# A change to a kernel

A Trainium2 kernel in raw Bass. Each change is traced through the code before it is run; then its result is given, and at the end why.

## The inputs

From the reference program:

~~~python
D_MODEL = 1024
BATCH = 1
SEQ = 256
DEPTH = 1
DEC_BATCH = 8
DEC_SEQ = 8
PAST_LEN = 2048
PAGE_SIZE = 128
N_META = 16
RET_HEADS = 4
RET_DK = D_MODEL // RET_HEADS
RET_DV = 2 * RET_DK
RET_CHUNK = 128
CONV_CH = D_MODEL
CONV_WIDTH = 31
N_EXPERTS = 16
N_GROUPS = 4
EXPERTS_PER_GROUP = N_EXPERTS // N_GROUPS
TOP_K = 2
D_EXPERT = D_MODEL
ROPE_BASE = 10000.0
LN_EPS = 1e-5
N_Q = RET_HEADS * RET_DK
N_K = RET_HEADS * RET_DK
N_V = RET_HEADS * RET_DV
N_G = RET_HEADS * RET_DV
N_GLU = 2 * CONV_CH
N_MERGE = 2 * D_MODEL
N_IN = N_Q + N_K + N_V + N_G + N_GLU + N_MERGE
SPLITS = (N_Q, N_Q + N_K, N_Q + N_K + N_V, N_Q + N_K + N_V + N_G,
          N_Q + N_K + N_V + N_G + CONV_CH, N_Q + N_K + N_V + N_G + N_GLU,
          N_Q + N_K + N_V + N_G + N_GLU + D_MODEL)
kernel_name = "retention_conformer_conv_grouped_moe_deepnorm_step"
_drawn_inputs = setup_inputs
def setup_inputs(seed: int = 0) -> dict:
    key = jax.random.key(seed)
    ks = jax.random.split(key, 24)
    f32 = jnp.float32
    beta = (8.0 * DEPTH) ** -0.25
    nrm = lambda k_, shp: jax.random.normal(k_, shp, dtype=f32)
    col_scale = jnp.ones((N_IN,), f32).at[N_Q + N_K:N_Q + N_K + N_V].set(beta)
    return {
        "x_prompt": nrm(ks[0], (BATCH, SEQ, D_MODEL)),
        "x_sample": nrm(ks[1], (DEC_BATCH, DEC_SEQ, D_MODEL)),
        "state_ret": 0.1 * nrm(ks[2], (DEPTH, DEC_BATCH, RET_HEADS, RET_DK, RET_DV)),
        "state_conv": 0.5 * nrm(ks[3], (DEPTH, DEC_BATCH, CONV_WIDTH - 1, CONV_CH)),
        "meta_tokens": nrm(ks[4], (N_META, D_MODEL)),
        "w_in": nrm(ks[5], (DEPTH, D_MODEL, N_IN)) * (D_MODEL ** -0.5) * col_scale,
        "b_in": 0.02 * nrm(ks[6], (DEPTH, N_IN)),
        "w_ret_o": nrm(ks[7], (DEPTH, N_V, D_MODEL)) * (N_V ** -0.5) * beta,
        "conv_w": nrm(ks[8], (DEPTH, CONV_WIDTH, CONV_CH)) * (CONV_WIDTH ** -0.5),
        "conv_b": 0.02 * nrm(ks[9], (DEPTH, CONV_CH)),
        "conv_ln_g": 1.0 + 0.02 * nrm(ks[10], (DEPTH, CONV_CH)),
        "conv_ln_b": 0.02 * nrm(ks[11], (DEPTH, CONV_CH)),
        "w_conv_o": nrm(ks[12], (DEPTH, CONV_CH, D_MODEL)) * (CONV_CH ** -0.5) * beta,
        "b_conv_o": 0.02 * nrm(ks[13], (DEPTH, D_MODEL)),
        "w_out": nrm(ks[14], (DEPTH, D_MODEL, D_MODEL)) * (D_MODEL ** -0.5) * beta,
        "ln1_g": 1.0 + 0.02 * nrm(ks[15], (DEPTH, D_MODEL)),
        "ln1_b": 0.02 * nrm(ks[16], (DEPTH, D_MODEL)),
        "ln2_g": 1.0 + 0.02 * nrm(ks[17], (DEPTH, D_MODEL)),
        "ln2_b": 0.02 * nrm(ks[18], (DEPTH, D_MODEL)),
        "w_router": nrm(ks[19], (D_MODEL, N_EXPERTS)) * (D_MODEL ** -0.5),
        "b_router": 0.01 * nrm(ks[20], (N_EXPERTS,)),
        "w_gate": nrm(ks[21], (DEPTH, N_EXPERTS, D_MODEL, D_EXPERT)) * (D_MODEL ** -0.5),
        "w_up": nrm(ks[22], (DEPTH, N_EXPERTS, D_MODEL, D_EXPERT)) * (D_MODEL ** -0.5),
        "w_down": nrm(ks[23], (DEPTH, N_EXPERTS, D_EXPERT, D_MODEL)) * (D_EXPERT ** -0.5) * beta,
    }
def setup_inputs(seed=0):
    import zlib
    import numpy as np
    out = dict(_drawn_inputs(seed))
    spreads = {}
    factors = {'conv_ln_g': 4.014,
     'conv_ln_b': 8.0,
     'b_conv_o': 3.886,
     'ln2_g': 8.191,
     'ln2_b': 8.308,
     'b_router': 2.851}
    for name, (base, spread) in spreads.items():
        noise = np.random.default_rng([zlib.crc32(name.encode()), seed]).standard_normal(out[name].shape)
        drawn = base * np.exp(spread * noise) if base else spread * noise
        out[name] = __import__('jax').numpy.asarray(drawn.astype(out[name].dtype))
    for name, factor in factors.items():
        out[name] = (out[name] * factor).astype(out[name].dtype)
    return out
~~~

## The kernel

This version passes the check below. Parts that the changes do not touch are left out, as marked.

~~~python
import numpy as np
import concourse.bass as bass
from concourse import mybir
from contextlib import ExitStack
D = 1024
KT = D // 128
H = 4
DK, DV = 256, 512
NB, NI = 8, 8
NS = NB * NI
NM, SEQ = 16, 256
NP = NM + SEQ
T = NS + NP
# ... lines 14 to 21 stand in the diff
EPS = 1e-5
ALPHA = 2.0 ** 0.25
OFF = dict(q=0, k=D, v=2 * D, g=4 * D, ua=6 * D, ub=7 * D, mr=8 * D, mc=9 * D)
ATT_W = [T - i * TT for i in range(NT)]
ATT_AT = [0, ATT_W[0], ATT_W[0] + ATT_W[1]]
HQ, HKP, HKS, HGAM, HS = 0, NS, NS + NT, NS + NT + NB, NS + NT + NB + 1
# ... lines 28 to 35 left out
VUB, VUA, VG, VCB, VCW = 0, 2, 4, 8, 10
NV = VCW + 2 * CW
# ... lines 38 to 51 stand in the diff
    dec = np.zeros((H, TT, sum(ATT_W)), f)
    tab = np.zeros((128, TBW), f)
    def put(name, a):
        tab[:a.shape[0], TB[name][0]:TB[name][1]] = a
    put("cos", np.cos(ang))
    put("sin", np.sin(ang))
    put("ident", np.eye(128))
    put("mean", np.full((128, 128), 1.0 / D))
    put("before", np.triu(np.ones((TT, TT)), 1))
    put("ones", np.ones((TT, TT)))
    heads = np.zeros((128, H, HS))
    for h in range(H):
        lg = log_g[h]
        full = np.where(ok, np.exp(np.maximum(diff, 0) * lg) * scale, 0.0)
        for i in range(NT):
            dec[h, :, ATT_AT[i]:ATT_AT[i] + ATT_W[i]] = full[i * TT:(i + 1) * TT, i * TT:]
# ... lines 68 to 75 stand in the diff
class Stage:
    def __init__(self, before, names, times=1):
# ... lines 78 to 80 left out
        turn = list(before.turn) if before else [0, 0]
        self.at, self.bank, self.local = {}, {}, {}
        self.per = [0] * 8
# ... lines 84 to 101 left out
    def used(self, name, it=0):
        b = self.bank[name]
        return it * self.per[b] + (self.uses0[b] + self.local[name])
# ... lines 105 to 118 left out
def program(nc, x_prompt, x_sample, state_ret, state_conv, meta_tokens, w_in, b_in, w_ret_o, conv_w, conv_b,
# ... lines 120 to 125 left out
    ds = bass.ds
    W2 = TT * 2
    ctx = ExitStack()
    with ctx:
        base = [(nc.sbuf_base + 31) // 32 * 32]
        high = [0]
        def sb(name, shape, dt=f32):
            size = 4 * int(np.prod(shape[1:]))
            t = nc.alloc_sbuf_tensor_at(name, shape, dt, offset=base[0])
            base[0] += (size + 31) // 32 * 32
            high[0] = max(high[0], base[0])
            return t
        def sem(name):
            return ctx.enter_context(nc.semaphore(name))
# ... lines 140 to 151 left out
        cT = sb("cT", [128, KT, T])
        retT = sb("retT", [128, KT, T])
        phase = base[0]
# ... lines 155 to 160 stand in the diff
        hs = sb("hs", [128, HS])
        sub = sb("sub", [128, 2, T])
        qr = sb("qr", [128, 2, T])
        kr = sb("kr", [128, 2, T])
        rt = sb("rt", [128, 4, T])
# ... lines 166 to 182 stand in the diff
        ps_out = sb("ps_out", [128, 2, DV])
        u_tok = sb("u_tok", [NS, 256])
        up_tok = sb("up_tok", [CW - 1, 256])
# ... lines 186 to 189 left out
        x_in = sb("x_in", [TT, NT, D])
# ... lines 191 to 195 left out
        x_tok = sb("x_tok", [TT, NT, D])
# ... lines 197 to 219 left out
        most = sb("most", [TT, 2])
# ... lines 221 to 256 left out
        bank = [ctx.enter_context(nc.psum_tensor(f"bank{i}", [128, 512], f32)) for i in range(8)]
        ident = tab[:, TB["ident"][0]:TB["ident"][1]]
        PRE = Stage(None, [f"Pxt{i}" for i in range(6)] + ["Pvec", "Pbqk", "Pvec2"])
# ... lines 260 to 266 stand in the diff
        GATE1 = Stage(MEAN, ["Fmc0", "Fmc1", "Fmr0", "Fmr1"])
# ... lines 268 to 293 left out
        group_done = sem("group_done")
        evac = [sem(f"evac{i}") for i in range(8)]
# ... lines 296 to 299 left out
        s_tab, s_x, s_rows, s_xhi = sem("s_tab"), sem("s_x"), sem("s_rows"), sem("s_xhi")
# ... lines 301 to 307 stand in the diff
        kds_ready, v_ready, vhi_ready, vlo_ready = (sem(n) for n in ("kds_ready", "v_ready", "vhi_ready", "vlo_ready"))
        conv_done = sem("conv_done")
        rv_ready, rstd_done = sem("rv_ready"), sem("rstd_done")
        dve_step = sem("dve_step")
# ... lines 312 to 315 left out
        s_xres, s_ln, s_ln2, s_wrt = sem("s_xres"), sem("s_ln"), sem("s_ln2"), sem("s_wrt")
# ... lines 317 to 335 left out
        nc_ok = ctx.enter_context(nc.allow_non_contiguous_dma("small vectors and slices of rows"))
        block = ctx.enter_context(nc.Block())
        def F_view(t, slot):
# ... lines 339 to 346 stand in the diff
            sp.sem_inc(mlo_ready, MLEAD)
# ... lines 348 to 356 stand in the diff
            def unit(units, u, it, parts, view=F_view):
                c = units.idx(u, it)
                at_least(sp, lo_ready, c - 1 + LEAD)
                alone(sp, waits_met)
                slot = u % 2
                for a, b, src in parts:
                    sp.dma_start(view(raw, slot)[:, :, a:b], src).then_inc(raw_full[slot], 16)
# ... lines 364 to 381 left out
            def pair_unit(v, it):
# ... lines 383 to 389 left out
                src = w[0][ds(e, 1)].rearrange("e (t p) n -> p (e t) n", p=128)
# ... lines 391 to 405 left out
            with sp.Else():
                for i in range(MR):
                    sp.wait_ge(mraw_full[i], 16)
                with sp.Fori(0, NE) as e:
                    for u in range(12):
                        c = U_MOE.idx(u, e)
                        sp.wait_ge(mlo_ready, c + (MLEAD + 1 - DR))
                        alone(sp, waits_met)
                        slot_ = u % DR
                        if u < 8:
                            src = (w_gate, w_up)[u % 2][0][ds(e, 1)].rearrange("e (t p) n -> p (e t) n", p=128)
                            sp.dma_start(F_view(mraw, slot_), src[:, :, 256 * (u // 2):256 * (u // 2) + 256]).then_inc(mraw_full[slot_], 16)
                        else:
                            n, half = divmod(u - 8, 2)
                            src = w_down[0][ds(e, 1)].rearrange("e (t p) n -> p (e t) n", p=128)
                            sp.dma_start(T_view(mraw, slot_), src[:, 4 * half:4 * half + 4, 512 * n:512 * n + 512]).then_inc(mraw_full[slot_], 16)
            sp.wait_ge(moe_done, 1)
            sp.dma_start(ln2_bc[:, 0, :], ln2_g.to_broadcast([TT, D])).then_inc(s_ln2, 16)
            sp.dma_start(ln2_bc[:, 1, :], ln2_b.to_broadcast([TT, D])).then_inc(s_ln2, 16)
            for t in range(NT):
                if t < NT - 1:
                    sp.wait_ge(y_ready, t + 1)
# ... lines 428 to 440 stand in the diff
                pool.dma_start(dst, src).then_inc(s_rows, 16)
            b_v = b_in[0].rearrange("(a p) -> a p", p=128)
            hj = lambda off, j: b_in[0, off:off + H * j * 128].rearrange("(h j p) -> j h p", h=H, j=j)
            rows(vrows[VUB:VUB + 2, :, :], hj(OFF["ub"], 2))
            rows(vrows[VUA:VUA + 2, :, :], hj(OFF["ua"], 2))
            rows(vrows[VG:VG + 4, :, :], hj(OFF["g"], 4))
            rows(vrows[VCB:VCB + 2, :, :], conv_b[0].rearrange("(h j p) -> j h p", h=H, j=2))
# ... lines 448 to 459 left out
            pool.wait_ge(group_done, PRE.done("vec2"))
# ... lines 461 to 469 left out
            for h in range(H):
# ... lines 471 to 493 left out
                pool.dma_start(new_conv_prompt[0, 0, :, ds(h * 256, 256)], up_tok[:, :]).then_inc(u_stored, 16)
# ... lines 495 to 498 left out
                for i in range(3):
                    pool.wait_ge(group_done, HEAD.done(f"g{i}", h))
# ... lines 501 to 505 left out
                pool.wait_ge(evac[HEAD.bank["ps1"]], HEAD.used("ps1", h) + 1)
# ... lines 507 to 513 left out
                pool.wait_ge(u_stored, h * (16 * (NB + 1)) + 16 * (NB + 1))
                if h == H - 1:
                    for b in range(NB):
                        pool.wait_ge(st_out[b], 16 * H)
# ... lines 518 to 526 stand in the diff
            pool.dma_start(ln_bc[:, 0, :], ln1_g.to_broadcast([TT, D])).then_inc(s_ln, 16)
            pool.dma_start(ln_bc[:, 1, :], ln1_b.to_broadcast([TT, D])).then_inc(s_ln, 16)
            pool.dma_start(new_conv_sample[0, :, 0:CW - 1 - NI, :], state_conv[0, :, NI:CW - 1, :]).then_inc(moved_up, 16)
            pool.wait_ge(group_done, WOUT.done("w12"))
# ... lines 531 to 538 left out
            with pool.If(pool.value_load(most_i[0:1, 0:1], min_val=0, max_val=T) <= CAP):
# ... lines 540 to 547 left out
                def stored(stage, p, it):
                    n = f"d{p}1"
                    pool.wait_ge(evac[stage.bank[n]], stage.used(n, it) + 1)
# ... lines 551 to 573 left out
        def _(pe):
            def group(stage, name, it, mms, begin=True, m=128, n=512):
                for out, a, b, s, e in mms:
                    i = pe.matmul(out, a, b, start=s, stop=e)
                i.then_inc(group_done, 1)
            def room(stage, name, it):
                at_least(pe, evac[stage.bank[name]], stage.used(name, it))
# ... lines 581 to 669 left out
            def dense_path():
                pe.wait_ge(x1lo_ready, 6)
                with pe.Fori(0, NE) as e:
                    for u in range(12):
                        pe.wait_ge(mlo_ready, U_MOE.idx(u, e) + (1 + MLEAD))
                        s = u % MH
                        if u < 8:
                            for m in range(2):
                                f_group(MOE, f"{'gu'[u % 2]}{2 * (u // 2) + m}", e, F_view(mhi, s), F_view(mlo, s), slice(m * 128, (m + 1) * 128), x1T_hi, x1T_lo)
                        else:
                            n, half = divmod(u - 8, 2)
                            if u == 8:
# ... lines 682 to 688 stand in the diff
                    b = bank[PRE.bank[n]]
                    turn(PRE, n, 0, [(b[:, i * TT:(i + 1) * TT], x_in[:, t, (4 * j + i) * 128:(4 * j + i + 1) * 128], TT) for i in range(4)])
# ... lines 691 to 697 left out
            for n in [f"xt{i}" for i in range(6)]:
                pe.wait_ge(evac[PRE.bank[n]], PRE.used(n) + 1)
            for h in range(H):
                for u, name in enumerate(("ub", "ua", "q", "k")):
# ... lines 702 to 707 left out
                    wh, wl = F_view(hi, u % 2), F_view(lo, u % 2)
                    for m in range(2):
                        cols = slice(m * 128, (m + 1) * 128) if u < 2 else slice(m, 256, 2)
                        f_group(HEAD, f"{name}{m}", h, wh, wl, cols, xT_hi, xT_lo)
                for c in range(2):
                    pe.wait_ge(evac[HEAD.bank[f"ua{c}"]], HEAD.used(f"ua{c}", h) + 1)
                b = bank[HEAD.bank["uS"]]
                turn(HEAD, "uS", h, [(b[0:NS, c * 128:(c + 1) * 128], us[:, c, :], 128) for c in range(2)])
                b = bank[HEAD.bank["uP"]]
                turn(HEAD, "uP", h, [(b[0:CW - 1, c * 128:(c + 1) * 128], E[:, c, EXT - CW + 1:EXT], 128) for c in range(2)])
# ... lines 718 to 721 left out
                for g, tiles in enumerate(((0, 1), (2,))):
# ... lines 723 to 739 left out
                for t in range(NT):
                    pe.wait_ge(evac[HEAD.bank[f"v{t}"]], HEAD.used(f"v{t}", h) + 1)
                    pe.wait_ge(evac[HEAD.bank[f"att{t}"]], HEAD.used(f"att{t}", h) + 1)
                for t in range(NT):
# ... lines 744 to 748 left out
                    if t == 0:
                        for a, l, r, s, e in mms:
                            pe.matmul(a, l, r, start=s, stop=e)
# ... lines 752 to 761 stand in the diff
                pe.wait_ge(vlo_ready, h + 1)
# ... lines 763 to 775 stand in the diff
                    turn(HEAD, f"oT{t}", h, [(b[:, j * TT:(j + 1) * TT], o_tok[:, t, j * 128:(j + 1) * 128], TT) for j in range(4)])
                for p in range(2):
                    name = f"ps{p}"
                    room(HEAD, name, h)
                    group(HEAD, name, h, [(bank[HEAD.bank[name]][:, :], kdp[:, t, p * 128:(p + 1) * 128], v_tok[:, t, :], t == 0, t == NT - 1) for t in range(NT)])
# ... lines 781 to 793 left out
            pe.wait_ge(evac[HEAD.bank["wr7"]], HEAD.used("wr7", H - 1) + 1)
# ... lines 795 to 841 left out
        def split_hi(act, units, stage, u, it, R, RH, src, dst, full, ready, used=0):
# ... lines 843 to 852 left out
        def took(stage, name, it=0):
            return evac[stage.bank[name]], stage.used(name, it) + 1
        @block.scalar
        def _(act):
# ... lines 857 to 860 left out
            def full(stage, name, it=0):
                act.wait_ge(group_done, stage.done(name, it))
                return bank[stage.bank[name]], evac[stage.bank[name]]
            for i in range(6):
                b, e = full(PRE, f"xt{i}")
                t, j = divmod(i, 2)
                act.activation(xT_hi[:, 4 * j:4 * j + 4, t * TT:(t + 1) * TT], b[:, 0:4 * TT].rearrange("p (k n) -> p k n", k=4), ACT.Copy).then_inc(s_xhi, 1)
            b, e = full(PRE, "vec")
            act.activation(vec[:, :, 0:NV], b[:, 0:H * NV].rearrange("p (h n) -> p h n", h=H), ACT.Copy).then_inc(e, 1)
# ... lines 870 to 875 left out
            act.activation(vec2[:, :], b[:, 0:40], ACT.Copy).then_inc(e, 1)
            act.wait_ge(raw_full[0], 16)
            act.activation(hi[:, 0, :], raw[:, 0, :], ACT.Copy).then_inc(hi_ready, 1)
            for h in range(H):
                S(U_HEAD, HEAD, 1, h)
                act.wait_ge(hv_ready, h * 2 + 2)
                for c in range(2):
                    b, e = full(HEAD, f"ub{c}", h)
                    act.activation(sub[:, c, :], b[:, 0:T], ACT.Sigmoid, bias=hv[:, VUB + c:VUB + c + 1]).then_inc(e, 1)
                S(U_HEAD, HEAD, 2, h)
# ... lines 886 to 892 stand in the diff
                b, e = full(HEAD, "uS", h)
                act.activation(u_tok[:, :], b[0:NS, 0:256], ACT.Copy).then_inc(e, 1)
                b, e = full(HEAD, "uP", h)
                act.activation(up_tok[:, :], b[0:CW - 1, 0:256], ACT.Copy).then_inc(e, 1)
                S(U_HEAD, HEAD, 6, h)
                S(U_HEAD, HEAD, 7, h)
# ... lines 899 to 905 stand in the diff
                act.activation(kdp[:, 2, :], b[0:TT, 0:256], ACT.Copy, scale=hs[0:TT, HKP + 2:HKP + 3]).then_inc(e, 1)
                act.wait_ge(v_ready, h + 1)
                act.activation(v_hi[:, :], v_tok[:, 0, :], ACT.Copy).then_inc(vhi_ready, 1)
                act.wait_ge(rope_ready, h * 4 + 4)
                for j in range(2):
                    for m in range(2 * j, 2 * j + 2):
                        b, e = full(HEAD, f"g{m}", h)
                        act.activation(rt[:, m, :], b[:, 0:T], ACT.Silu, bias=hv[:, VG + m:VG + m + 1]).then_inc(e, 1)
# ... lines 914 to 917 left out
                for t in range(NT):
                    act.wait_ge(*took(HEAD, f"oT{t}", h))
                    act.activation(sg_hi[:, :, t * TT:(t + 1) * TT], sg_f[:, :, :], ACT.Copy).then_inc(sghi_ready, 1)
                for p in range(2):
                    b, e = full(HEAD, f"ps{p}", h)
                    act.activation(ps_out[:, p, :], b[:, :], ACT.Copy).then_inc(e, 1)
                S(U_HEAD, HEAD, 10, h)
            S(U_GATE, GATE, 1, 0)
            def normalised():
                act.wait_ge(rv_ready, NORMS + 1)
                act.activation(rstd_c[:, :], rstd_c[:, :], ACT.Sqrt).then_inc(rstd_done, 1)
                for k in range(KT):
                    act.wait_ge(cn_ready, k + 1)
                    act.activation(cT[:, k, :], cT[:, k, :], ACT.Silu, scale=vec2[:, V2["lng"] + k:V2["lng"] + k + 1],
                                   bias=vec2[:, V2["lnb"] + k:V2["lnb"] + k + 1]).then_inc(csilu_ready, 1)
# ... lines 933 to 1011 left out
            with act.Else():
# ... lines 1013 to 1017 left out
                with act.Fori(0, NE) as e_:
                    for u in range(14):
# ... lines 1020 to 1029 left out
                        else:
                            for m in range(2):
                                act.wait_ge(*took(MOE, f"u{2 * j + m}", e_))
                            act.activation(h_hi[:, 2 * j:2 * j + 2, :], h_f[:, :, :], ACT.Copy).then_inc(hhi_ready, 1)
# ... lines 1034 to 1037 left out
        def _(dve):
            step = {"base": 0, "it": 0, "n": 0, "local": 0, "sem": dve_step}
            def count(ins):
                ins.then_inc(step["sem"], 1)
                step["local"] += 1
                return step["it"] * step["n"] + (step["base"] + step["local"])
            def link(ins):
                dve.wait_ge(step["sem"], count(ins))
            def turns(it, n):
                step.update(base=step["base"] + step["local"], it=it, n=n, local=0)
            def turns_end(times):
                assert step["local"] == step["n"], step
                step.update(base=step["base"] + step["n"] * times, it=0, n=0, local=0)
# ... lines 1051 to 1053 left out
                split_lo(dve, U_MOE, u, it, DR, MH, mraw, mhi, mlo, mhi_ready, mlo_ready)
            def full(stage, name, it=0):
# ... lines 1056 to 1065 stand in the diff
                a = (slice(None), slice(4 * j, 4 * j + 4), slice(t * TT, (t + 1) * TT))
                dve.wait_ge(s_xhi, i + 1)
                dve.tensor_tensor(xT_lo[a], b[:, 0:4 * TT].rearrange("p (k n) -> p k n", k=4), xT_hi[a].bitcast(f32), ALU.subtract).then_inc(e, 1)
            dve.wait_ge(s_tab, 16)
# ... lines 1070 to 1091 stand in the diff
                dve.tensor_copy(hs[:, :], tab[:, ds(h * HS + TB["heads"][0], HS)]).then_inc(hv_ready, 1)
                dve.wait_ge(hv_ready, h * 2 + 2)
                for u in (1, 2):
                    L(U_HEAD, u, h)
                for c in range(2):
# ... lines 1097 to 1106 stand in the diff
                    for m, (f0, f1) in enumerate(((cos, sin), (sin, cos))):
                        b, e = full(HEAD, f"{name}{m}", h)
                        bias = hv[:, VQK + 2 * n + m:VQK + 2 * n + m + 1]
                        dve.scalar_tensor_tensor(rt[:, 2 * m, :], b[:, 0:T], bias, f0, ALU.add, ALU.mult)
                        dve.scalar_tensor_tensor(rt[:, 2 * m + 1, :], b[:, 0:T], bias, f1, ALU.add, ALU.mult).then_inc(e, 1)
                    for m in range(2):
                        dve.wait_ge(*took(HEAD, f"{name}{m}", h))
                    dve.tensor_tensor(r[:, 0, :], rt[:, 0, :], rt[:, 2, :], ALU.subtract).then_inc(rope_ready, 1)
                    dve.tensor_tensor(r[:, 1, :], rt[:, 1, :], rt[:, 3, :], ALU.add).then_inc(rope_ready, 1)
# ... lines 1116 to 1127 stand in the diff
                for t in range(NT):
                    b, e = full(HEAD, f"v{t}", h)
                    dve.tensor_tensor(v_tok[:, t, :], b[0:TT, :], vb[:, :], ALU.add).then_inc(e, 1)
                dve.wait_ge(*took(HEAD, "v0", h))
                dve.sem_inc(v_ready, 1)
                conv(0, h, 12, 18)
# ... lines 1134 to 1140 stand in the diff
                dve.wait_ge(dec_full, h * 16 + 16)
                def decayed(t):
                    b, e = full(HEAD, f"att{t}", h)
                    a = slice(ATT_AT[t], ATT_AT[t] + ATT_W[t])
                    dve.tensor_tensor(att[:, a], b[0:TT, 0:ATT_W[t]], dec[:, a], ALU.mult).then_inc(e, 1)
# ... lines 1146 to 1148 left out
                dve.tensor_tensor(v_lo[:, :], v_tok[:, 0, :], v_hi[:, :].bitcast(f32), ALU.subtract).then_inc(vlo_ready, 1)
# ... lines 1150 to 1155 left out
                for n, ts in enumerate(((0, 1), (2,))):
# ... lines 1157 to 1161 left out
                    tt = slice(ts[0], ts[-1] + 1)
                    link(dve.tensor_scalar(rs[:, 0, tt], mv[:, tt, 1], EPS, None, ALU.add))
                    dve.reciprocal(rs[:, 0, tt], rs[:, 0, tt]).then_inc(rv_ready, 1)
                    dve.wait_ge(rstd_done, h * 2 + (n + 1))
# ... lines 1166 to 1175 stand in the diff
                    cols = slice(t * TT, (t + 1) * TT)
                    b, e = full(HEAD, f"oT{t}", h)
                    dve.tensor_tensor(sg_f[:, :, :], b[:, 0:4 * TT].rearrange("p (j n) -> p j n", j=4), rt[:, :, cols], ALU.mult).then_inc(e, 1)
                    dve.wait_ge(sghi_ready, h * NT + (t + 1))
                    dve.tensor_tensor(sg_lo[:, :, cols], sg_f[:, :, :], sg_hi[:, :, cols].bitcast(f32), ALU.subtract).then_inc(sglo_ready, 1)
                    dve.wait_ge(sglo_ready, h * NT + (t + 1))
                for m in range(8):
                    b, e = full(HEAD, f"wr{m}", h)
                    dve.tensor_tensor(retT[:, m, :], b[:, 0:T], retT[:, m, :], ALU.add).then_inc(e, 1)
# ... lines 1185 to 1187 left out
                dve.wait_ge(*took(HEAD, "wr7", h))
# ... lines 1189 to 1192 left out
            for k in range(KT):
                dve.tensor_tensor(cT[:, k, :], cT[:, k, :], b[:, 0:T], ALU.subtract).then_inc(csub_ready, 1)
# ... lines 1195 to 1199 left out
            dve.tensor_scalar(rstd_c[:, :], b[:, 0:T], EPS, None, ALU.add).then_inc(e, 1)
# ... lines 1201 to 1204 left out
            for k in range(KT):
                dve.tensor_tensor(cT[:, k, :], cT[:, k, :], rstd_c[:, :], ALU.mult).then_inc(cn_ready, 1)
            L(U_GATE, 7, 0)
            dve.wait_ge(chi_ready, 1)
            dve.tensor_tensor(c_lo[:, :, :], cT[:, :, :], c_hi[:, :, :].bitcast(f32), ALU.subtract).then_inc(clo_ready, 1)
            L(U_CONV, 0, 0)
            L(U_CONV, 1, 0)
            for n in ("mc0", "mc1", "mr0", "mr1"):
                dve.wait_ge(*took(GATE2, n, 1))
            link(dve.tensor_tensor(retT[:, :, :], retT[:, :, :], gr[:, :, :], ALU.mult))
            for j in range(2):
                for u in range(2):
                    for m in range(2):
                        k = 4 * j + 2 * u + m
                        b, e = full(CONV, f"c{2 * u + m}", j)
                        dve.scalar_tensor_tensor(gc[:, k, :], b[:, 0:T], vec2[:, V2["bco"] + k:V2["bco"] + k + 1], gc[:, k, :], ALU.add, ALU.mult).then_inc(e, 1)
                    L(U_CONV, 2 + u, j)
                for m in range(4):
                    dve.wait_ge(*took(CONV, f"c{m}", j))
                ks = slice(4 * j, 4 * j + 4)
                dve.tensor_tensor(gc[:, ks, :], gc[:, ks, :], retT[:, ks, :], ALU.add).then_inc(mf_ready, 1)
                dve.wait_ge(mf_ready, j + 1)
                dve.wait_ge(mhi_done, j + 1)
# ... lines 1228 to 1234 stand in the diff
                    link(dve.bn_stats(mst_[:, t, 6 * n:6 * n + 6], x[:, t, 512 * n:512 * n + 512]))
                link(dve.bn_aggr(mmv_[:, t, 0:2], mst_[:, t, 0:12]))
                link(dve.tensor_scalar(mmv_[:, t, 2:3], mmv_[:, t, 1:2], EPS, None, ALU.add))
                dve.reciprocal(mmv_[:, t, 2:3], mmv_[:, t, 2:3]).then_inc(rv_ready, 1)
                dve.wait_ge(rstd_done, k + t + 1)
                i = dve.tensor_scalar(x[:, t, :], x[:, t, :], mmv_[:, t, 0:1], mmv_[:, t, 3:4], ALU.subtract, ALU.mult)
# ... lines 1241 to 1246 left out
                dve.tensor_tensor(x[:, t, :], x[:, t, :], bc[:, 1, :], ALU.add).then_inc(ready, 1)
            for n in range(2):
                for t in range(NT):
                    b, e = full(WOUT, f"w{n}{t}")
                    cols = slice(512 * n, 512 * n + 512)
                    dve.scalar_tensor_tensor(x1[:, t, cols], x_tok[:, t, cols], ALPHA, b[0:TT, :], ALU.mult, ALU.add).then_inc(e, 1)
                    if n:
                        for q in range(2):
                            dve.wait_ge(*took(WOUT, f"w{q}{t}"))
# ... lines 1256 to 1418 left out
    inputs = {**inputs, **constants()}
# ... lines 1420 to 1431 left out
~~~

## The check

Each version is built for the chip and then run in the instruction-level simulator with its race detector on. The run must end, and the outputs must be finite and agree with the reference within bounds. A version can fail by a data race, a semaphore race, a deadlock, NaN or inf, wrong values, a read of memory that it has not written, or a refusal by the build. The simulator fills memory that was never written with NaN and refuses most reads of bytes that still belong to an earlier tile. The race detector takes semaphore waits and drains, with what follows from them, as order. Queue order serves between TensorE's matmuls and transposes, except in the row-tile case below; on another engine it does not order a compute instruction's write after an earlier compute instruction's read, whatever the distance. It also counts as data races, when nothing orders them, two engines on one PSUM bank and 32-partition quadrant, reads included; two matmuls from different row tiles of one tiling mode into one bank and quadrant; and two Pool instructions in which different Q7 cores both read or both write the same 16 partitions, the cores being counted from each operand's start partition. A wait on an engine's compute instruction covers its earlier compute instructions. Most reads of SBUF or PSUM bytes last written under another tensor's name are refused, padding included.

## Change 1, to the kernel above

~~~diff
--- before.py
+++ after.py
@@ -14,8 +14,9 @@
 TT = 112
 NT = T // TT
 CW = 31
-EL = NB * (CW - 1 + NI)
-EXT = EL + CW - 1 + NP
+EXT = CW - 1 + NP
+NW, WW = T // NI, CW - 1 + NI
+QC = 2 * NI
 NE, NG, EG = 16, 4, 4
 CAP = 96
 PAST = 2048
@@ -38,14 +39,24 @@
 VQK = NV
 NVQ = NV + 4
 V2 = dict(mc=0, mr=8, lng=16, lnb=24, bco=32)
+def place(b):
+    return 32 * (b % 4) + NI * (b // 4)
+def token_order():
+    order = []
+    for c in range(4):
+        order += [(c + 4 * r) * NI + i for r in range(2) for i in range(NI)]
+        if c < 3:
+            order += [NS + 16 * c + i for i in range(16)]
+    return np.array(order + list(range(TT, T)))
 def constants():
     f = np.float32
     log_g = np.log(f(1.0) - f(2.0) ** (f(-5.0) - np.arange(H, dtype=f))).astype(np.float64)
-    pos = np.concatenate([PAST + np.arange(NS) % NI, np.arange(NP)]).astype(f)
+    order = token_order()
+    pos = np.concatenate([PAST + np.arange(NS) % NI, np.arange(NP)]).astype(f)[order]
     inv = (10000.0 ** (-np.arange(0, DK, 2, dtype=np.float64) / DK)).astype(f)
     ang = (pos[None, :] * inv[:, None]).astype(f).astype(np.float64)
-    step = np.concatenate([np.arange(NS) % NI, np.arange(NP)])
-    seq = np.concatenate([np.arange(NS) // NI, np.full(NP, NB)])
+    step = np.concatenate([np.arange(NS) % NI, np.arange(NP)])[order]
+    seq = np.concatenate([np.arange(NS) // NI, np.full(NP, NB)])[order]
     diff = step[None, :] - step[:, None]
     ok = (seq[None, :] == seq[:, None]) & (diff >= 0)
     scale = DK ** -0.5
@@ -68,8 +79,9 @@
         heads[:, h, HQ:HQ + NS] = np.exp((np.arange(NS) % NI + 1.0) * lg)[None, :]
         kp = np.where(seq == NB, np.exp((NP - 1.0 - step) * lg) * scale, 0.0)
         heads[:TT, h, HKP:HKP + NT] = kp.reshape(NT, TT).T
-        for b in range(NB):
-            heads[:NS, h, HKS + b] = np.where(np.arange(NS) // NI == b, np.exp((NI - 1.0 - np.arange(NS) % NI) * lg) * scale, 0.0)
+        for r in range(2):
+            mine = (seq[:TT] < NB) & (seq[:TT] // 4 == r)
+            heads[:TT, h, HKS + r] = np.where(mine, np.exp((NI - 1.0 - step[:TT]) * lg) * scale, 0.0)
         heads[:, h, HGAM] = np.exp(NI * lg)
     put("heads", heads.reshape(128, -1))
     return {"tables": tab, "decay": dec}
@@ -155,6 +167,7 @@
         st = sb("st", [128, NB, 2, DV])
         dec = sb("dec", [TT, sum(ATT_W)])
         E = sb("E", [128, 2, EXT])
+        W = sb("W", [128, 2, NW * WW])
         us = sb("us", [128, 2, NS])
         hist = sb("hist", [120, 2, 256])
         hv = sb("hv", [128, NVQ])
@@ -166,17 +179,17 @@
         v_tok = sb("v_tok", [TT, NT, DV])
         vb = sb("vb", [TT, DV])
         kdp = sb("kdp", [TT, NT, 256])
-        kds_hi = sb("kds_hi", [TT, NB, 256], f32r)
+        kds_hi = sb("kds_hi", [TT, 2, 256], f32r)
         v_hi = sb("v_hi", [TT, DV], f32r)
         att = sb("att", [TT, sum(ATT_W)])
-        qdiag = sb("qdiag", [128, 2, NB * (NS + NI)])
+        qdiag = sb("qdiag", [128, 2, NB, QC])
         o_tok = sb("o_tok", [TT, NT, DV])
         sg_f = sb("sg_f", [128, 4, TT])
         sg_hi = sb("sg_hi", [128, 4, T], f32r)
         sg_lo = sb("sg_lo", [128, 4, T], f32r)
         after = base[0]
         base[0] -= 2 * 4 * 4 * T
-        kds_lo = sb("kds_lo", [TT, NB, 256], f32r)
+        kds_lo = sb("kds_lo", [TT, 2, 256], f32r)
         v_lo = sb("v_lo", [TT, DV], f32r)
         assert base[0] <= after
         base[0] = after
@@ -260,7 +273,7 @@
         HEAD = Stage(PRE, ["Fub0", "Fub1", "Fua0", "Fua1", "Phist0", "Phist1", "Fq0", "Fq1", "Fk0", "Fk1",
                            "PuS", "PuP", "-vp0", "-vp1", "-vp2", "Pv0", "Pv1", "Pv2", "Pkt0", "Pkt1",
                            "Patt0", "Patt1", "Fg0", "Fg1", "Patt2", "Fg2", "Fg3", "Po0", "Po1", "Po2"]
-                     + [f"Pst{b}{p}" for b in range(NB) for p in range(2)]
+                     + [f"Pst{c + 4 * r}{p}" for r in range(2) for p in range(2) for c in range(4)]
                      + [f"PoT{i}" for i in range(NT)] + ["Pps0", "Pps1"] + [f"Fwr{m}" for m in range(8)], H)
         GATE = Stage(HEAD, ["Fmc0", "Fmc1", "Fmr0", "Fmr1"])
         MEAN = Stage(GATE, ["Pmean"])
@@ -301,7 +314,7 @@
         st_full = [sem(f"st_full{b}") for b in range(NB)]
         st_out = [sem(f"st_out{b}") for b in range(NB)]
         dec_full, hist_full, vb_full = sem("dec_full"), sem("hist_full"), sem("vb_full")
-        hv_ready = sem("hv_ready")
+        hv_ready, windows_ready = sem("hv_ready"), sem("windows_ready")
         rope_ready, qdiag_ready = sem("rope_ready"), sem("qdiag_ready")
         sghi_ready, sglo_ready = sem("sghi_ready"), sem("sglo_ready")
         out_sem, ps_stored, u_stored = sem("out_sem"), sem("ps_stored"), sem("u_stored")
@@ -339,8 +352,21 @@
             return t[:, slot, :].rearrange("p (k n) -> p k n", k=KT)
         def T_view(t, slot):
             return t[:, slot, :].rearrange("p (k n) -> p k n", k=4)
-        def samples(ap):
-            return ap[:, 0:EL].rearrange("p (b w) -> p b w", b=NB)
+        def seqs(ap):
+            return ap[:, 0:128].rearrange("p (c r i) -> p c r i", c=4, i=NI)[:, :, 0:2, :]
+        def early(ap):
+            return ap[:, 0:96].rearrange("p (c r i) -> p c r i", c=3, i=NI)[:, :, 2:4, :]
+        def windows(c):
+            return W[:, c, :].rearrange("p (n w) -> p n w", n=NW)
+        def prompt_windows(c, j0, j1):
+            a = E[:, c, NI * j0:NI * j0 + WW]
+            return bass.AP(a.tensor, a.offset, [list(a.ap[0]), [NI, j1 - j0], [1, WW]])
+        def seq_windows(c):
+            w = windows(c)
+            return w[:, 0:16, :].rearrange("p (c r) w -> p c r w", c=4)[:, :, 0:2, :]
+        def early_windows(c):
+            w = windows(c)
+            return w[:, 0:12, :].rearrange("p (c r) w -> p c r w", c=3)[:, :, 2:4, :]
         @block.sync
         def _(sp):
             sp.sem_inc(lo_ready, LEAD)
@@ -348,9 +374,11 @@
             for i in range(8):
                 sp.sem_inc(evac[i], 1)
             sp.dma_start(tab[:], tables).then_inc(s_tab, 16)
-            sp.dma_start(x_in[0:NS, 0, :], x_sample.rearrange("b i d -> (b i) d")).then_inc(s_x, 16)
-            sp.dma_start(x_in[NS:NS + NM, 0, :], meta_tokens).then_inc(s_x, 16)
-            sp.dma_start(x_in[NS + NM:TT, 0, :], x_prompt[0, 0:TT - NS - NM, :]).then_inc(s_x, 16)
+            for b in range(NB):
+                sp.dma_start(x_in[place(b):place(b) + NI, 0, :], x_sample[b]).then_inc(s_x, 16)
+            sp.dma_start(x_in[16:32, 0, :], meta_tokens).then_inc(s_x, 16)
+            for c in range(1, 3):
+                sp.dma_start(x_in[32 * c + 16:32 * c + 32, 0, :], x_prompt[0, 16 * c - NM:16 * c + 16 - NM, :]).then_inc(s_x, 16)
             for t in range(1, NT):
                 a = t * TT - NS - NM
                 sp.dma_start(x_in[:, t, :], x_prompt[0, a:a + TT, :]).then_inc(s_x, 16)
@@ -428,13 +456,16 @@
                 else:
                     sp.wait_ge(normed, NT)
                 if t == 0:
-                    sp.dma_start(y_sample.rearrange("b i d -> (b i) d"), y[0:NS, 0, :]).then_inc(out_sem, 16)
-                    sp.dma_start(y_prompt[0, 0:TT - NS - NM, :], y[NS + NM:TT, 0, :]).then_inc(out_sem, 16)
+                    for b in range(NB):
+                        sp.dma_start(y_sample[b], y[place(b):place(b) + NI, 0, :]).then_inc(out_sem, 16)
+                    for c in range(1, 3):
+                        sp.dma_start(y_prompt[0, 16 * c - NM:16 * c + 16 - NM, :], y[32 * c + 16:32 * c + 32, 0, :]).then_inc(out_sem, 16)
                 else:
                     a = t * TT - NS - NM
                     sp.dma_start(y_prompt[0, a:a + TT, :], y[:, t, :]).then_inc(out_sem, 16)
-            sp.wait_ge(out_sem, 16 * (NT + 1))
+            sp.wait_ge(out_sem, 16 * (NB + 2 + NT - 1))
         N_ROWS = 12
+        X_LOADS = NB + 3 + NT - 1
         @block.gpsimd
         def _(pool):
             def rows(dst, src):
@@ -518,9 +549,11 @@
                 pool.sem_inc(head_stored, 1)
             pool.wait_ge(group_done, GATE.start())
             pool.wait_ge(evac[HEAD.bank["wr7"]], HEAD.used("wr7", H - 1) + 1)
-            pool.dma_start(x_tok[0:NS, 0, :], x_sample.rearrange("b i d -> (b i) d")).then_inc(s_xres, 16)
-            pool.dma_start(x_tok[NS:NS + NM, 0, :], meta_tokens).then_inc(s_xres, 16)
-            pool.dma_start(x_tok[NS + NM:TT, 0, :], x_prompt[0, 0:TT - NS - NM, :]).then_inc(s_xres, 16)
+            for b in range(NB):
+                pool.dma_start(x_tok[place(b):place(b) + NI, 0, :], x_sample[b]).then_inc(s_xres, 16)
+            pool.dma_start(x_tok[16:32, 0, :], meta_tokens).then_inc(s_xres, 16)
+            for c in range(1, 3):
+                pool.dma_start(x_tok[32 * c + 16:32 * c + 32, 0, :], x_prompt[0, 16 * c - NM:16 * c + 16 - NM, :]).then_inc(s_xres, 16)
             for t in range(1, NT):
                 a = t * TT - NS - NM
                 pool.dma_start(x_tok[:, t, :], x_prompt[0, a:a + TT, :]).then_inc(s_xres, 16)
@@ -682,7 +715,7 @@
                                 pe.wait_ge(hlo_ready, e * 4 + 4)
                             t_unit(MOE, half, None, [f"d{n}{t}" for t in range(NT)], e, T_view(mhi, s), T_view(mlo, s), h_hi, h_lo)
             pe.wait_ge(s_tab, 16)
-            pe.wait_ge(s_x, 16 * 5)
+            pe.wait_ge(s_x, 16 * X_LOADS)
             for t in range(NT):
                 for j in range(2):
                     n = f"xt{2 * t + j}"
@@ -752,10 +785,11 @@
                         pe.wait_ge(qdiag_ready, h * 2 + 2)
                         for b in range(NB):
                             pe.wait_ge(st_full[b], h * 16 + 16)
-                        o64 = bank[HEAD.bank[name]][0:NS, :]
-                        for b in range(NB):
+                        for r in range(2):
                             for p in range(2):
-                                i = pe.matmul(o64, qdiag[:, p, b * NS:(b + 1) * NS], st[:, b, p, :], start=False, stop=(b == NB - 1 and p == 1), skip_group_check=True)
+                                for c in range(4):
+                                    i = pe.matmul(bank[HEAD.bank[name]][32 * c:32 * c + QC, :], qdiag[:, p, c + 4 * r, :], st[:, c + 4 * r, p, :],
+                                                  start=False, stop=(r == 1 and p == 1), skip_group_check=True)
                         i.then_inc(group_done, 1)
                     else:
                         group(HEAD, name, h, mms)
@@ -763,13 +797,17 @@
                 pe.wait_ge(evac[HEAD.bank["kt0"]], HEAD.used("kt0", h) + 1)
                 pe.wait_ge(evac[HEAD.bank["kt1"]], HEAD.used("kt1", h) + 1)
                 alone(pe, waits_met)
-                for b in range(NB):
+                for r in range(2):
                     for p in range(2):
-                        name = f"st{b}{p}"
-                        room(HEAD, name, h)
-                        out, cols = bank[HEAD.bank[name]][:, :], slice(p * 128, (p + 1) * 128)
-                        group(HEAD, name, h, [(out, kds_hi[:, b, cols], v_hi[:, :], True, False), (out, kds_hi[:, b, cols], v_lo[:, :], False, False),
-                                              (out, kds_lo[:, b, cols], v_hi[:, :], False, True)])
+                        cols = slice(p * 128, (p + 1) * 128)
+                        for c in range(4):
+                            room(HEAD, f"st{c + 4 * r}{p}", h)
+                        for n, (a, v) in enumerate(((kds_hi, v_hi), (kds_hi, v_lo), (kds_lo, v_hi))):
+                            for c in range(4):
+                                rows = slice(32 * c, min(32 * c + 32, TT))
+                                i = pe.matmul(bank[HEAD.bank[f"st{c + 4 * r}{p}"]][:, :], a[rows, r, cols], v[rows, :], start=n == 0, stop=n == 2)
+                                if n == 2:
+                                    i.then_inc(group_done, 1)
                 for t in range(NT):
                     pe.wait_ge(evac[HEAD.bank[f"o{t}"]], HEAD.used(f"o{t}", h) + 1)
                     b = bank[HEAD.bank[f"oT{t}"]]
@@ -886,7 +924,11 @@
                 S(U_HEAD, HEAD, 3, h)
                 for c in range(2):
                     b, e = full(HEAD, f"hist{c}", h)
-                    act.activation(samples(E[:, c, :])[:, :, 0:CW - 1], b[:, 0:240].rearrange("p (b w) -> p b w", b=NB), ACT.Copy).then_inc(e, 1)
+                    act.activation(seq_windows(c)[:, :, :, 0:CW - 1], b[:, 0:240].rearrange("p (r c w) -> p c r w", r=2, c=4), ACT.Copy).then_inc(e, 1)
+                for c in range(2):
+                    act.wait_ge(*took(HEAD, f"ua{c}", h))
+                    act.activation(early_windows(c), prompt_windows(c, 0, 6).rearrange("p (c r) w -> p c r w", c=3), ACT.Copy)
+                    act.activation(windows(c)[:, 14:NW, :], prompt_windows(c, 6, 34), ACT.Copy).then_inc(windows_ready, 1)
                 for u in (4, 5):
                     S(U_HEAD, HEAD, u, h)
                 act.wait_ge(head_stored, h + 1)
@@ -899,7 +941,7 @@
                 b, e = full(HEAD, "kt0", h)
                 for t in range(2):
                     act.activation(kdp[:, t, :], b[0:TT, t * 256:(t + 1) * 256], ACT.Copy, scale=hs[0:TT, HKP + t:HKP + t + 1])
-                for s in range(NB):
+                for s in range(2):
                     i = act.activation(kds_hi[:, s, :], b[0:TT, 0:256], ACT.Copy, scale=hs[0:TT, HKS + s:HKS + s + 1])
                 i.then_inc(kds_ready, 1)
                 b, e = full(HEAD, "kt1", h)
@@ -1056,10 +1098,10 @@
                 dve.wait_ge(group_done, stage.done(name, it))
                 return bank[stage.bank[name]], evac[stage.bank[name]]
             dve.memset(zeros[:, :], 0.0).then_inc(zero_ready, 1)
-            i = dve.memset(E[:, :, EL:EL + CW - 1], 0.0)
+            i = dve.memset(E[:, :, 0:CW - 1], 0.0)
             count(i)
             count(dve.memset(retT[:, :, :], 0.0))
-            count(dve.memset(qdiag[:, :, :], 0.0))
+            count(dve.memset(qdiag[:, :, :, :], 0.0))
             for i in range(6):
                 b, e = full(PRE, f"xt{i}")
                 t, j = divmod(i, 2)
@@ -1070,22 +1112,20 @@
             for n in ("vec", "bqk", "vec2"):
                 dve.wait_ge(*took(PRE, n))
             dve.wait_ge(dve_step, 3)
-            conv_last = [None, None]
+            conv_last = [None]
             def conv(c, h, w0, w1):
-                out = cT[:, ds(h * 2 + c, 1), :].rearrange("p a n -> p (a n)")
-                parts = [(out[:, NS:T], lambda w: E[:, c, EL + w:EL + w + NP]),
-                         (out[:, 0:NS].rearrange("p (b i) -> p b i", b=NB), lambda w: samples(E[:, c, :])[:, :, w:w + NI])]
+                out = cT[:, h * 2 + c, :].rearrange("p (n i) -> p n i", i=NI)
                 for w in range(w0, w1):
                     tap = hv[:, VCW + c * CW + w:VCW + c * CW + w + 1]
-                    for q, (o, src) in enumerate(parts):
-                        if w == 0:
-                            ins = dve.tensor_scalar(o, src(w), tap, hv[:, VCB + c:VCB + c + 1], ALU.mult, ALU.add)
-                        else:
-                            dve.wait_ge(dve_step, conv_last[q])
-                            ins = dve.scalar_tensor_tensor(o, src(w), tap, o, ALU.mult, ALU.add)
-                        conv_last[q] = count(ins)
+                    src = windows(c)[:, :, w:w + NI]
+                    if w == 0:
+                        ins = dve.tensor_scalar(out, src, tap, hv[:, VCB + c:VCB + c + 1], ALU.mult, ALU.add)
+                    else:
+                        dve.wait_ge(dve_step, conv_last[0])
+                        ins = dve.scalar_tensor_tensor(out, src, tap, out, ALU.mult, ALU.add)
+                    conv_last[0] = count(ins)
                 if w1 == CW:
-                    dve.wait_ge(dve_step, conv_last[1])
+                    dve.wait_ge(dve_step, conv_last[0])
             L(U_HEAD, 0, 0)
             for h in range(H):
                 dve.tensor_copy(hv[:, :], vec[:, ds(h, 1), :].rearrange("p a n -> p (a n)")).then_inc(hv_ready, 1)
@@ -1097,10 +1137,11 @@
                     b, e = full(HEAD, f"ua{c}", h)
                     dve.wait_ge(*took(HEAD, f"ub{c}", h))
                     bias = hv[:, VUA + c:VUA + c + 1]
-                    dve.scalar_tensor_tensor(samples(E[:, c, :])[:, :, CW - 1:CW - 1 + NI], b[:, 0:NS].rearrange("p (b i) -> p b i", b=NB),
-                                             bias, sub[:, c, 0:NS].rearrange("p (b i) -> p b i", b=NB), ALU.add, ALU.mult)
-                    dve.scalar_tensor_tensor(us[:, c, :], b[:, 0:NS], bias, sub[:, c, 0:NS], ALU.add, ALU.mult)
-                    dve.scalar_tensor_tensor(E[:, c, EL + CW - 1:EXT], b[:, NS:T], bias, sub[:, c, NS:T], ALU.add, ALU.mult).then_inc(e, 1)
+                    g = sub[:, c, :]
+                    for o in (seq_windows(c)[:, :, :, CW - 1:WW], us[:, c, :].rearrange("p (r c i) -> p c r i", r=2, c=4)):
+                        dve.scalar_tensor_tensor(o, seqs(b), bias, seqs(g), ALU.add, ALU.mult)
+                    dve.scalar_tensor_tensor(E[:, c, CW - 1:CW - 1 + 48].rearrange("p (c r i) -> p c r i", c=3, r=2), early(b), bias, early(g), ALU.add, ALU.mult)
+                    dve.scalar_tensor_tensor(E[:, c, CW - 1 + 48:EXT], b[:, TT:T], bias, g[:, TT:T], ALU.add, ALU.mult).then_inc(e, 1)
                 L(U_HEAD, 3, h)
                 cos, sin = tab[:, TB["cos"][0]:TB["cos"][1]], tab[:, TB["sin"][0]:TB["sin"][1]]
                 for n, (name, r) in enumerate((("q", qr), ("k", kr))):
@@ -1116,12 +1157,14 @@
                     dve.wait_ge(rope_ready, h * 4 + (2 * n + 2))
                     L(U_HEAD, 4 + n, h)
                 for p in range(2):
-                    dve.tensor_tensor(qdiag[:, p, :].rearrange("p (b x) -> p b x", b=NB)[:, :, 0:NI],
-                                      qr[:, p, 0:NS].rearrange("p (b i) -> p b i", b=NB),
-                                      hs[:, HQ:HQ + NS].rearrange("p (b i) -> p b i", b=NB), ALU.mult).then_inc(qdiag_ready, 1)
+                    for r in range(2):
+                        i = dve.tensor_tensor(qdiag[:, p, 4 * r:4 * r + 4, NI * r:NI * r + NI], seqs(qr[:, p, :])[:, :, r, :],
+                                              hs[:, HQ:HQ + 32].rearrange("p (b i) -> p b i", b=4), ALU.mult)
+                    i.then_inc(qdiag_ready, 1)
                 for c in range(2):
                     dve.wait_ge(*took(HEAD, f"hist{c}", h))
                     dve.wait_ge(*took(HEAD, f"ua{c}", h))
+                dve.wait_ge(windows_ready, h * 2 + 2)
                 conv(0, h, 0, 12)
                 L(U_HEAD, 6, h)
                 dve.wait_ge(vb_full, h * 16 + 16)
@@ -1134,7 +1177,7 @@
                 L(U_HEAD, 7, h)
                 dve.wait_ge(kds_ready, h + 1)
                 b, e = full(HEAD, "kt0", h)
-                for s in range(NB):
+                for s in range(2):
                     i = dve.scalar_tensor_tensor(kds_lo[:, s, :], b[0:TT, 0:256], hs[0:TT, HKS + s:HKS + s + 1],
                                                  kds_hi[:, s, :].bitcast(f32), ALU.mult, ALU.subtract)
                 i.then_inc(e, 1)
@@ -1166,10 +1209,11 @@
                     for t in ts:
                         b, e = full(HEAD, f"o{t}", h)
                         dve.tensor_scalar(o_tok[:, t, :], b[0:TT, :], mv[:, t, 0:1], rs[:, 1, t:t + 1], ALU.subtract, ALU.mult).then_inc(e, 1)
-                for s in range(NB):
+                for r in range(2):
                     for p in range(2):
-                        b, e = full(HEAD, f"st{s}{p}", h)
-                        dve.scalar_tensor_tensor(st[:, s, p, :], st[:, s, p, :], hs[:, HGAM:HGAM + 1], b[:, :], ALU.mult, ALU.add).then_inc(e, 1)
+                        for s in range(4 * r, 4 * r + 4):
+                            b, e = full(HEAD, f"st{s}{p}", h)
+                            dve.scalar_tensor_tensor(st[:, s, p, :], st[:, s, p, :], hs[:, HGAM:HGAM + 1], b[:, :], ALU.mult, ALU.add).then_inc(e, 1)
                 for m in range(4):
                     dve.wait_ge(*took(HEAD, f"g{m}", h))
                 for t in range(NT):
@@ -1228,7 +1272,7 @@
                 dve.tensor_tensor(m_lo[:, ks, :], gc[:, ks, :], m_hi[:, ks, :].bitcast(f32), ALU.subtract).then_inc(mlo_done, 1)
             L(U_WOUT, 2, 0)
             L(U_WOUT, 3, 0)
-            dve.wait_ge(s_xres, 16 * 5)
+            dve.wait_ge(s_xres, 16 * X_LOADS)
             dve.wait_ge(s_ln, 32)
             def layernorm(x, t, bc, mst_, mmv_, k, ready):
                 for n in range(2):
~~~

### Trace

1. Hunks in order.
- Constants: EXT drops to 30+272 = 302. NW = 336/8 = 42, WW = 38, QC = 16 are new.
- `place`, `token_order`, `constants`: tile 0 is permuted. The HKS columns shrink to two used ones.
- SBUF: `W` is added; `kds_hi`, `kds_lo` and `qdiag` shrink.
- HEAD stage: the order of the `st` names changes to r, p, c.
- `windows_ready` is a new semaphore; the view helpers are new.
- SP and Pool DMAs of `x_in`, `x_tok` and `y`: new row slices and counts.
- PE: o0 adds 16-column products; the `st` groups use 32-row slices.
- ACT: history goes into W, E is copied into W, two kds copies remain.
- DVE: memsets, `conv`, gating, `qdiag`, `kds_lo` and the `st` order change.

2. Token order. For c = 0 the rows are sequence 0 at 0..7, sequence 4 at 8..15, and meta at 16..31. For c = 1 they are sequence 1 at 32, sequence 5 at 40, and stream positions 16..31 at 48..63. For c = 3 only sequences 3 and 7 appear, at 96..111. The total is 64+48 = 112 = TT, and `range(TT, T)` continues at stream position 48. `place(7)` = 96+8 = 104 agrees. `pos`, `step` and `seq` all take `[order]`, so the masks and `kp` follow. A key in tile i still serves only queries in tile i or later, as `full[i * TT:(i + 1) * TT, i * TT:]` needs.

3. DMA counts. `x_in` gets 8 samples, 1 meta, 2 pieces and 2 tiles, which is 13. X_LOADS = 8+3+3-1 = 13. The c = 1 piece takes `x_prompt[0, 0:16]` into rows 48..63; c = 2 takes 16..31 into rows 80..95; tile 1 starts at a = 112-80 = 32. `x_tok` repeats this, and its wait is also 16 * 13. Output: 8+2+2 = 12 stores, and the wait is 16 * (8+2+2). Each wait is for the full total, so sharing one semaphore is safe: only the full count certifies that all the data landed.

4. Convolution layout. Window n covers tokens 8n..8n+7. Sequences sit at n = 0, 1, 4, 5, 8, 9, 12, 13, and early prompt groups at 2, 3, 6, 7, 10, 11. `windows(c)[:, 14:NW, :]` holds 28 more. `prompt_windows(c, 0, 6)` reads E from 8j for 38 columns; group 33 ends at 264+38 = 302 = EXT. E[0:30] is zeroed once, E[30:78] receives the 48 early tokens, and E[78:302] receives 224 = T-TT. Are all bytes of W written before conv? Sequence windows get 0..29 from ACT and 30..37 from DVE; the rest get all 38 from ACT. Yes.

5. History order: `b[:, 0:240]` is split `(r c w)` with r = 2, c = 4, w = 30, and b = 4r+c. The `us` view uses the same split, so `u_tok` keeps natural sequence order. Operands have three free dimensions at most, for example [4,2,8]. The Trainium skill's pages on SBUF and on DVE scalar operands give a 4-D operand layout and a three-3-D-pattern layout, so these fit.

6. Could ACT copy E before DVE has written it? `act.wait_ge(*took(HEAD, f"ua{c}", h))` waits for the increment on the last E write, and that covers the earlier DVE instructions, the memset included. Could conv read W early? Before `conv(0, h, 0, 12)` DVE waits for hist and ua evacuation and `windows_ready` at 2h+2: 2 for h = 0, 8 for h = 3. Each c adds one on its second copy, which covers the first.

7. Reuse by the next head. ACT overwrites W history in h+1 while DVE might still read it for h? ACT first passes `act.wait_ge(hv_ready, h * 2 + 2)` for h+1, whose increments come from DVE copies after conv's final `dve.wait_ge(dve_step, conv_last[0])`. Closed. DVE overwrites E in h+1: ACT's reads were waited for through `windows_ready`. DVE overwrites its own W columns: conv's `dve_step` wait orders those reads. A single `conv_last` suffices because there is now one instruction per tap, and each in-place tap waits for the one before.

8. New wait, new cycle? ACT now blocks on ua before S(4). DVE's ua needs PE's ua and ACT's ub, both fed by units 0 and 1, already split by ACT. DVE's L(3) follows ua and ACT's S(3) precedes the new wait. No cycle.

9. `qdiag`: sequence c+4r writes columns 8r..8r+7; the other half keeps its memset zero. `seqs(qr)[:, :, r, :]` is [4,8], like `hs[:, HQ:HQ + 32]` split by 4. The memset is still one of three counted before `dve.wait_ge(dve_step, 3)`. PE writes rows 32c..32c+15 of o0: start partitions 0, 32, 64, 96 are legal column tiles per the Trainium skill's TensorE page. These are contractions over 128 rows, so no differing row tiles arise. The att product into o0 covers all four quadrants and sets the bits there, so `start=False` adds. The opening flags of `mms` stand in left-out lines. The increment sits on the last matmul, and it covers the earlier ones.

10. `st` products. Rows 32c..32c+31 (96..111 for c = 3) of `kds_hi` and `v_hi` share start partitions, a legal row tile. In column r only the rows of sequence c+4r are nonzero, so the 32-row sum is exact. Do different row tiles meet in one bank? Each c has its own name, and `Pst` lists four c in a row. The bank assignment in `Stage` is left out; four consecutive names need four banks of the P class. Within one bank, the three terms use one row tile. Before the next batch, `room` waits for DVE's evacuation, which itself waits for `group_done`, so reuse across row tiles is ordered by semaphores.

11. `group_done` order: increments at n = 2 come c = 0..3, for r, then p. This is the HEAD name order, and DVE evacuates in the same order. Could row tiles let increments arrive out of order? The Trainium skill's TensorE page says matmuls start and complete in program order even when tiled, and the count follows that. Waiting for four rooms at once asks only for evacuation of earlier occupants such as o0..o2, which DVE performs before any `st`, so no cycle appears if the P class has at least four banks.

12. Space: W adds 2*42*38*4 = 12768 bytes. E saves 2432, `qdiag` 3584, `kds_hi` 6144. Net growth is 608 bytes; the total cannot be formed. `kds_lo` and `v_lo` need 4096 of the 10752 overlaid bytes. `sg_hi` is written after `took(oT)`, which follows DVE's evacuation of every `st`, so the overlay stays ordered. Which later-phase tensors land on W is in left-out lines.

13. Downstream: `x_tok`, the LayerNorm rows, experts and stores all keep one row order, and per-row work does not care about it. `uP` still reads the last 30 columns of E.

14. Weighing: no printed line gives a fault. The riskiest new access is the four concurrent row tiles of `st`, closed by `room(HEAD, f"st{c + 4 * r}{p}", h)` with one bank per c. The remaining doubt is the unseen bank count and how strictly increments across row tiles are judged. The forecast is a pass.

Verdict before the run: it passes the check (chance of passing: 75 in 100).

### Result

The version was refused by the build.

~~~text
AssertionError: scalar_tensor_tensor: out lowers to [[3192, 128], [152, 4], [38, 2], [1, 8]], which has 3 free dimensions of more than one element; the compiler back end takes at most two besides the partition dimension (contiguous dimensions merge: slice or rearrange the operand so that they do, or issue one scalar_tensor_tensor per outer index) (the compiler back end: "ScalarTensorTensor instruction requires 2D or 3D inputs")
  line 1473, in kernel: program(nc, *args)
  line 1079, in program: @block.vector
  line 1142, in _: dve.scalar_tensor_tensor(o, seqs(b), bias, seqs(g), ALU.add, ALU.mult)
~~~

## Trying a fix

The message refuses `dve.scalar_tensor_tensor(o, seqs(b), bias, seqs(g), ALU.add, ALU.mult)`: its `out` keeps three free dimensions, and this instruction takes two besides the partitions. The first `o` is `seq_windows(c)[:, :, :, CW - 1:WW]`: c steps 4*38 = 152, r steps 38, and only 8 of 38 columns are taken, so nothing merges. Step 5 allowed three free dimensions, which this instruction does not. The second `o`, the view of `us` split `(r c i)` and read as c, r, i, has steps 8, 32, 1 and is the same slip. `seqs` merges to [32,4],[1,16]; in the `E` write the output merges to 48 and `early` to [32,3],[1,16], so that line stands. A repair issues one instruction per r: each operand is then 4 by 8, and W and `us` keep their layouts.

~~~diff
--- before.py
+++ after.py
@@ -1139,6 +1139,7 @@
                     bias = hv[:, VUA + c:VUA + c + 1]
                     g = sub[:, c, :]
-                    for o in (seq_windows(c)[:, :, :, CW - 1:WW], us[:, c, :].rearrange("p (r c i) -> p c r i", r=2, c=4)):
-                        dve.scalar_tensor_tensor(o, seqs(b), bias, seqs(g), ALU.add, ALU.mult)
+                    for r in range(2):
+                        for o in (seq_windows(c)[:, :, r, CW - 1:WW], us[:, c, 32 * r:32 * r + 32].rearrange("p (c i) -> p c i", c=4)):
+                            dve.scalar_tensor_tensor(o, seqs(b)[:, :, r, :], bias, seqs(g)[:, :, r, :], ALU.add, ALU.mult)
                     dve.scalar_tensor_tensor(E[:, c, CW - 1:CW - 1 + 48].rearrange("p (c r i) -> p c r i", c=3, r=2), early(b), bias, early(g), ALU.add, ALU.mult)
                     dve.scalar_tensor_tensor(E[:, c, CW - 1 + 48:EXT], b[:, TT:T], bias, g[:, TT:T], ALU.add, ALU.mult).then_inc(e, 1)
~~~

Each operand now has two free dimensions, 4 and 8, and sequence c+4r still lands at column 32r+8c of `us`. The four writes precede the last `E` write, whose increment covers them, and none is counted, so no wait value moves. The `E` line relies on merging, as the message describes it. The remaining risk is a fault the refusal hid, mainly in the row tiles of `st` and the left-out bank assignment. A pass is more likely than not. Chance of passing: 72 in 100.

The patched version failed with a data race.

~~~text
RaceCondition: Single-core race (core 0)
WRITE(gc_101) without proper synchronization with prior op READ(W_65) which is DVE instruction #620, but this WRITE is only synchronized with DVE instructions through #618.
Prior Instruction I-11773 : DVE TensorScalarPtr wait:S[dve_step]>=277 out=[dt.float32@cT_60_set+2352:[[2688, 128], [1, 336]]] in=[dt.float32@W_65_set+1621:[[3192, 128], [38, 42], [1, 8]], dt.float32@hv_68_set+66:[[76, 128], [1, 1]], dt.float32@cT_60_set+2352:[[2688, 128], [1, 336]]] op0=AluOpType.mult reverse0=False op1=AluOpType.add reverse1=False apply_transpose=False is_tensor_scalar_addr=False is_scalar_tensor_tensor=True is_tensor_tensor_scan=False negate_second_output=False  update:S[dve_step]++1
[cut]
~~~

### A second try, on top of the first

The run shows the first fault gone: the version builds, and a fault that the refusal hid now appears. A write to `gc` hits bytes that a `conv` read of `W` still needs. The read starts at 1621 = 42*38 + 25 and uses `hv` column 66 = 10 + 31 + 25, so it is tap 25 of c = 1; `cT` offset 2352 = 7*336 makes it head 3. The write is ordered only through DVE instruction 618, the read is 620. Its engine is cut; likely ACT, whose gates start after wr7's matmuls while the last taps run. The change set this off by adding `W` where `gc` later lies. Its `dve_step` wait orders DVE alone. A repair must signal finished windows to later writers; moving `W` would need left-out totals. Pool's `x_tok` loads wait for wr7 likewise.

~~~diff
--- before.py
+++ after.py
@@ -315,5 +315,5 @@
         st_out = [sem(f"st_out{b}") for b in range(NB)]
         dec_full, hist_full, vb_full = sem("dec_full"), sem("hist_full"), sem("vb_full")
-        hv_ready, windows_ready = sem("hv_ready"), sem("windows_ready")
+        hv_ready, windows_ready, windows_free = sem("hv_ready"), sem("windows_ready"), sem("windows_free")
         rope_ready, qdiag_ready = sem("rope_ready"), sem("qdiag_ready")
         sghi_ready, sglo_ready = sem("sghi_ready"), sem("sglo_ready")
@@ -550,4 +550,5 @@
             pool.wait_ge(group_done, GATE.start())
             pool.wait_ge(evac[HEAD.bank["wr7"]], HEAD.used("wr7", H - 1) + 1)
+            pool.wait_ge(windows_free, 2 * H)
             for b in range(NB):
                 pool.dma_start(x_tok[place(b):place(b) + NI, 0, :], x_sample[b]).then_inc(s_xres, 16)
@@ -966,4 +967,5 @@
                 S(U_HEAD, HEAD, 10, h)
             S(U_GATE, GATE, 1, 0)
+            act.wait_ge(windows_free, 2 * H)
             def normalised():
                 act.wait_ge(rv_ready, NORMS + 1)
@@ -1127,4 +1129,5 @@
                 if w1 == CW:
                     dve.wait_ge(dve_step, conv_last[0])
+                    dve.sem_inc(windows_free, 1)
             L(U_HEAD, 0, 0)
             for h in range(H):
~~~

Each head should finish `conv` once for c = 0 and once for c = 1, so `windows_free` reaches 2 * H = 8 only after every read of `W`; ACT and Pool then write behind it. A cycle would need DVE's last taps to wait for a later unit of ACT, and ACT's wait stands behind `S(U_GATE, GATE, 1, 0)`. The risks are a writer other than ACT or Pool, left-out `conv` calls, and another hidden fault. Chance of passing: 70 in 100.

The patched version passed the check.

The pass shows that holding ACT and Pool behind the last reads of `W` removes the race. That ACT wrote `gc`, and where the last taps lie, was inferred, since those lines are left out. The patch cures the fault and keeps the whole change. What ACT and Pool do behind the new waits now starts only after the last taps. Pool's wait, which no run tested alone, is not proven necessary; the patched version was not run on a chip.

## Why change 1 failed

The limit on free dimensions belongs to the instruction, not to operands in general; the build's message states it for `scalar_tensor_tensor`. Before the change, `samples(...)` selected sequences by b and i alone, so its operands stayed within the limit.

The refusal hid a second fault. A tensor of a later phase may share bytes with `W` only if its writer is ordered after the last read of `W`, and the race detector takes that order from semaphore waits and drains. An evacuation that precedes those reads does not give it. Before the change the taps read `E`, and that version passes the check; what kept later writers off `E` stands in left-out lines. `W` brought a new range of bytes and a signal for its filling, `windows_ready`, but none for its release to a later phase.

On a chip. The build refuses this version, so no program exists and nothing reaches a chip.

The trace in hindsight. Step 5 went wrong: "Operands have three free dimensions at most, for example [4,2,8]. ... so these fit." It counted correctly, then took a general 4-D operand layout as licence for every opcode. The DVE page's "three 3-D patterns", which step 5 also cited, describes the one layout `s3s3d3_tt`; step 5 carried it over to `scalar_tensor_tensor`, whose "2D or 3D" in the message counts the partition dimension. In the earlier kernel the printed operands of that instruction had at most two free dimensions.

Step 7's "Closed" holds for the next head, where `hv_ready` follows the last taps, but the last head has no such successor. Step 12 touched the second fault when it said that later-phase tensors on `W` stand in left-out lines. It did not ask what orders their writers after the last tap, and step 14 left this out of its remaining doubt.

Step 14's "no printed line gives a fault" falls with step 5, since the refused line is printed, and its forecast falls with it. Step 11's "arrive out of order" question was closed by the TensorE page's program-order statement. Step 10's doubt about banks is not a fault: the patched version keeps those `st` products unchanged.

To carry over. When a change re-slices a `scalar_tensor_tensor` operand, write out its steps and counts, merge contiguous dimensions, and check that at most two free dimensions remain; a general 4-D operand layout does not settle the limit of one instruction. When it adds a tensor whose bytes a later phase reuses, find the wait or drain that orders each later writer after the last read, in the last iteration too.
